# A change to a kernel

A Trainium2 kernel in raw Bass. Each change is traced through the code before it is run; then its result is given, and at the end why.

## The inputs

From the reference program:

~~~python
D_MODEL = 2048
BATCH = 1
SEQ = 256
DEPTH = 1
S5_WIDTH = D_MODEL // 2
S5_GROUP = 16
S5_GROUPS = S5_WIDTH // S5_GROUP
S5_STATE = 64
S5_DT_MIN = 0.001
S5_DT_MAX = 0.1
DN_HEADS = 8
DN_DK = 128
DN_DV = 128
DN_QK_WIDTH = DN_HEADS * DN_DK
DN_V_WIDTH = DN_HEADS * DN_DV
DN_CONV = 4
DN_CHUNK = 64
DN_DT_MIN = 0.001
DN_DT_MAX = 0.1
FFN_DIM = 5632
FFN_CONV = 3
NORM_EPS = 1e-6
OFF_U = S5_WIDTH
OFF_QKV = OFF_U + 2 * DN_QK_WIDTH + DN_V_WIDTH
OFF_Z = OFF_QKV + DN_V_WIDTH
OFF_BETA = OFF_Z + DN_HEADS
OFF_ALPHA = OFF_BETA + DN_HEADS
OFF_GS = OFF_ALPHA + D_MODEL
N_IN = OFF_GS + D_MODEL
SPLITS = [OFF_U, OFF_QKV, OFF_Z, OFF_BETA, OFF_ALPHA, OFF_GS]
GRID_W = 64
CTX_LEN = 256
D_MIX = D_MODEL
D_ATTN = D_MIX // 2
D_RWKV = D_MIX - D_ATTN
HEAD_DIM = 64
N_HEADS_A = D_ATTN // HEAD_DIM
N_KV_HEADS = 4
GQA_GROUP = N_HEADS_A // N_KV_HEADS
WINDOW = 128
BLOCK = 128
BAND = BLOCK + 2 * WINDOW
ROPE_BASE = 10000.0
RWKV_HEAD = 64
N_HEADS_R = D_RWKV // RWKV_HEAD
def setup_inputs(seed=0):
    out = dict(first_inputs(seed))
    for name, value in second_inputs(seed + 1).items():
        if name != "x":
            out[name + "_2"] = value
    return out
def setup_inputs(seed=0):
    import zlib
    import numpy as np
    out = dict(_drawn_inputs(seed))
    spreads = {}
    factors = {'mix_norm_w': 4.271,
     's5_log_dt': 38.352,
     's5_a_re': 64.0,
     's5_a_im': 38.128,
     's5_b_re': 52.584,
     's5_b_im': 54.912,
     's5_c_re': 53.32,
     's5_c_im': 53.736,
     'dn_norm_w': 8.0,
     'ffn_norm_w': 3.855,
     'final_norm_w': 2.742,
     'ada_b_2': 2.781,
     'norm1_g_2': 5.249,
     'norm2_g_2': 26.113,
     'attn_sink_2': 8.0,
     'w_up_2': 13.557,
     'k_k_2': 200.0,
     'k_a_2': 5.173,
     'lnx_g_2': 172.43,
     'lnx_b_2': 200.0,
     'w0_2': 3.664}
    for name, (base, spread) in spreads.items():
        noise = np.random.default_rng([zlib.crc32(name.encode()), seed]).standard_normal(out[name].shape)
        drawn = base * np.exp(spread * noise) if base else spread * noise
        out[name] = jnp.asarray(drawn.astype(out[name].dtype))
    for name, factor in factors.items():
        out[name] = (out[name] * factor).astype(out[name].dtype)
    return out
~~~

## The kernel

This version passes the check below. Parts that the changes do not touch are left out, as marked.

~~~python
import concourse.bass as bass
from concourse import mybir
from contextlib import ExitStack
import numpy as np
F32 = mybir.dt.float32
F32R = mybir.dt.float32r
U32 = mybir.dt.uint32
ALU = mybir.AluOpType
ACT = mybir.ActivationFunctionType
AX = mybir.AxisListType
ds = bass.ds
P = 128
# ... lines 13 to 33 left out
    def did(self, name):
        assert self.names[self.k % len(self.names)] == name, (self.names[self.k % len(self.names)], name)
        self.k += 1
        return self.sem
    def at(self, i, name):
        return self.sem, i * len(self.names) + (self.names.index(name) + 1)
    def before(self, i, bodies=1):
# ... lines 41 to 55 left out
PARAMS = [("mix_norm", 16), ("ffn_norm", 16), ("final_norm", 16), ("a_re", 32), ("a_im", 32),
          ("log_dt", 32), ("s5_d", 8), ("conv", 96), ("dn_norm", 1), ("a_log", 1), ("dt_bias", 1),
          ("ffn_conv", 264), ("ada_b", 96), ("norm1", 16), ("norm2", 16), ("final2", 16),
          ("sink", 16), ("ts_prev", 28), ("ts_next", 28), ("w0", 16), ("a0", 16), ("k_k", 8),
# ... lines 60 to 65 left out
def program(nc, d):
    ctx = ExitStack()
    with ctx:
# ... lines 69 to 73 left out
        def steps(name, names):
            return Steps(sem(name), names.split())
# ... lines 76 to 158 left out
        po = [ctx.enter_context(nc.psum_tensor(f"po{n}", [P, 512], F32)) for n in range(4)]
        pa = [ctx.enter_context(nc.psum_tensor(f"pa{n}", [P, 512], F32)) for n in range(4)]
# ... lines 161 to 167 left out
        na = steps("na", "sq0 sq1 sq2 sq3 sqrt")
        nv = steps("nv", "var rec h0 h1 h2 h")
        np_ = steps("np_", "sum")
        sa = steps("split_act", "hi0 hi1 hi2 hi3")
        sv = steps("split_dve", "lo0 lo1 lo2 lo3")
# ... lines 173 to 196 left out
        def products(pe, rnd, k, tiles, bank, act_hi, act_lo, first, last, turn=None):
# ... lines 198 to 237 left out
        def norm_pe(pe, n):
# ... lines 239 to 242 left out
            mm.then_inc(np_.did("sum"), 1)
        def norm_dve(dve, n, w, out, x=x):
            dve.wait_ge(*np_.at(n, "sum"))
# ... lines 246 to 275 left out
        def freed(phase, i, per, o, r_off=0):
# ... lines 277 to 280 left out
        def settle(eng):
            eng.sem_inc(settled, 1)
# ... lines 283 to 290 left out
        cva = steps("cva", "silu")
# ... lines 292 to 294 left out
        s5ca = steps("s5_coef_act", "dt mag sin half")
        s5cv = steps("s5_coef_dve", "p1 p2 done")
        s5t = steps("s5_turns", "f0 f1 f2")
        s5g = steps("s5_trig", "sp sn hs sq cos")
        s5v = steps("s5_v", "c0 c1 c2 c3 v0 v1 v2 zr zi x0 x1 x2")
        s5_bu, s5_read, s5_sum, s5_gelu = sem("s5_bu"), sem("s5_read"), sem("s5_sum"), sem("s5_gelu")
        gate_done = sem("gate_done")
        una, unp = steps("unit_act", q_names([f"sq{p}" for p in range(8)] + ["sqrt"])), \
            steps("unit_pe", q_names([f"sum{p}" for p in range(8)] + [f"bc{p}" for p in range(8)]))
        unv = steps("unit_dve", q_names(["zero one hot s0 s1 eps rec"] + [f"mul{p}" for p in range(8)]))
        rwa = steps("rows_act", "beta exp ln ea egc kdec cols")
        rwv = steps("rows_dve", "neg g gc kdec")
        rwp = steps("rows_pe", "cols")
        dna = steps("dn_a", q_names(["e1 bv"] + [f"vn{c}" for c in range(NCH)] + ["sq o"]))
        dnv = steps("dn_v", q_names(["df kb el qg kg kd em at aqm aq init"]
                                    + [f"ur{c} st{c}" for c in range(NCH)] + ["var"]))
        dnp = steps("dn_p", q_names(["eg be gc kt kk kq vt"] + [f"ks{c} vn{c} o{c} st{c}" for c in range(NCH)] + ["sum"]))
        dn_wide = sem("dn_wide")
        dnta, dntv = steps("dn_tail_a", "sqrt"), steps("dn_tail_v", "rec o1 o2")
# ... lines 314 to 316 left out
        glu_v = steps("glu_v", "out")
        mrg_v, mrg_a, mrg_lo = steps("mrg_v", "sum"), sem("mrg_hi"), sem("mrg_lo")
# ... lines 319 to 628 left out
        def unit_act(act):
            for p in range(8):
                act.wait_ge(conv_read, 16)
                if p >= 2:
                    act.wait_ge(*unp.at(0, f"sum{p - 2}"))
# ... lines 634 to 641 left out
        def unit_pe(pe):
            yield
            for p in range(8):
# ... lines 645 to 652 left out
                mm.then_inc(unp.did(f"sum{p}"), 1)
# ... lines 654 to 669 left out
        def unit_dve(dve):
# ... lines 671 to 676 left out
            dve.tensor_reduce(n_s[S], ident[S, 0:8], AX.X, ALU.add).then_inc(unv.did("s0"), 1)
            dve.wait_ge(*unv.at(0, "s0"))
            dve.tensor_scalar(n_s[S], n_s[S], float(P) - 1.0, 1.0, ALU.mult, ALU.add).then_inc(unv.did("s1"), 1)
# ... lines 680 to 684 left out
            dve.wait_ge(*unv.at(0, "s1"))
# ... lines 686 to 819 left out
        def narrow(bank, first=0):
# ... lines 821 to 823 left out
        def blocks_pe(pe, n, sets, k, outs, lhs, rhs):
            settle(pe)
# ... lines 826 to 898 left out
        def dn_act(act, i):
# ... lines 900 to 905 left out
            act.wait_ge(*dnp.at(i, "vt"))
# ... lines 907 to 949 left out
        def dn_dve(dve, i):
# ... lines 951 to 981 left out
            dve.tensor_tensor(i_a[:], b4(0), i_a[:], ALU.mult).then_inc(dnv.did("at"), 1)
# ... lines 983 to 1005 left out
            dve.wait_ge(*dnp.at(i, "sum"))
            dve.tensor_scalar(d_nr[:], b2(0), 1.0 / P, EPS, ALU.mult, ALU.add).then_inc(dnv.did("var"), 1)
            yield
        def dn_pe(pe, i):
# ... lines 1010 to 1032 left out
            each(lambda a, t, m, s: pe.transpose(pa[3][:, m], v[:, a, s], ident[:]), "vt")
# ... lines 1034 to 1064 left out
            pe.matmul(pa[0][:], ones[:], d_qg[:], start=True, stop=True).then_inc(dnp.did("sum"), 1)
# ... lines 1066 to 1113 left out
                    if i == 0 and t == late:
                        pe.wait_ge(branch_lo, 2)
                    if late <= t < 24 + late:
                        next(glu)
                    what, b = DN_ADA.get(i * DN_TURNS + t, (None, 0))
                    if what == "chunk":
                        if b % 4 == 0:
                            pe.wait_ge(ada_read, b // 4)
                        ada_chunk(pe, b, po[3])
                    if what == "columns":
                        ada_columns(pe, b, ada_row_d, po[3])
        xc = sb("xc", [KD, T], A0 + 32)
        T2 = 2 * T
        zkv = sb("zkv", [16, T2], A0 + 32)
        zk, zv = zkv[:, 0:8, :], zkv[:, 8:16, :]
        zl = sb("zl", [2, T2], A0 + 64)
        kv = sb("kv", [4, T2], A0 + 68)
        zg = sb("zg", [2, T], A0 + 76)
        zr = sb("zr", [8, T], A0)
        q = sb("q", [8, T], A0 + 8)
        ts0 = sb("ts0", [28], A0 + 78)
        AT = A0 + 78.25
        t_cos = sb("t_cos", [T], AT)
        t_sin = sb("t_sin", [T], AT + 1)
        t_perm = sb("t_perm", [P], AT + 2)
        t_rot = sb("t_rot", [T], AT + 2.5)
        t_band = sb("t_band", [2, T2], AT + 3.5)
        t_dg = sb("t_dg", [4, P], AT + 7.5)
        t_st = [sb(f"t_st{e}", [4, 4], AT + 9.5 + e / 16) for e in range(2)]
        t_v = sb("t_v", [4, T], A0 + 16)
        t_s = [sb(f"t_s{e}", [4, T2], H0 + 8 * e) for e in range(2)]
        t_pt = sb("t_pt", [4, 4, P], H0 + 16)
        def pair(name, shape, offset, size):
            return [sb(f"{name}{e}", shape, offset + e * size) for e in range(2)]
        R2, R3, R4, RAW = A0 + 16, A0 + 68, A0 + 78.25, 32
        k_s, k_a, k_kd = pair("k_s", [T], H0, 1), pair("k_a", [T], H0 + 2, 1), pair("k_kd", [T], H0 + 4, 1)
        k_cs, k_gi, k_gp = pair("k_cs", [T], H0 + 6, 1), pair("k_gi", [T], H0 + 8, 1), pair("k_gp", [T], H0 + 10, 1)
        k_nt = pair("k_nt", [4, C], H0 + 8, 1)
        k_x, k_bo = k_s[0], k_a[0]
        k_bh, k_kh = pair("k_bh", [T], H0 + 12, 1), pair("k_kh", [T], H0 + 14, 1)
        j_a = {x: pair(f"j_a_{x}", [4, C], H0 + 16 + 2 * n, 1) for n, x in enumerate("cl")}
        j_inv = {x: pair(f"j_inv_{x}", [4, C], H0 + 20 + 2 * n, 1) for n, x in enumerate("cl")}
        j_p, j_work = pair("j_p", [4, C], 76, 1), pair("j_work", [4, C], 78, 1)
        k_ah, k_g = pair("k_ah", [4, T], H0 + 24, 4), pair("k_g", [4, T], R2, 4)
        k_vt = sb("k_vt", [8, P], R2 + 8)
        k_rh = pair("k_rh", [2, T], R2 + 12, 2)
        k_bk = pair("k_bk", [2, 8, P], RAW, 8)
        k_nv = pair("k_nv", [4, 2, P], 16, 4)
        k_ab, k_ak = pair("k_ab", [2, 4, C], 24, 2), pair("k_ak", [2, 4, C], 60, 2)
        k_masks = sb("k_masks", [11, C], R3)
        k_bd = sb("k_bd", [P], R3 + 2.75)
        k_w = sb("k_w", [4, P], R3 + 3.25)
        k_vs = sb("k_vs", [T], R3 + 5.25)
        k_st = pair("k_st", [P], R3 + 6.25, 0.5)
        k_rst, k_nrm, k_gt = (sb(n, [T], R4 + o) for o, n in enumerate(("k_rst", "k_nrm", "k_gt")))
        k_bv = sb("k_bv", [2, T], R4 + 3)
        k_y, k_ln = sb("k_y", [T], R4 + 5), sb("k_ln", [T], R4 + 6)
        k_kk = sb("k_kk", [T2], R4 + 7)
        k_u = [sb("k_u0", [P], R3 + 7.25), sb("k_u1", [P], R4 + 9)]
        k_S, k_ur = pair("k_S", [P], 84.5, 0.5), pair("k_ur", [P], 85.5, 0.5)
        o_hi = sb("o_hi", [KD, T], H0, F32R)
        o_lo = sb("o_lo", [KD, T], H0 + 16, F32R)
        def order(e):
            return range(NCH) if e == 0 else range(NCH - 1, -1, -1)
        xc_in = sem("xc_in")
        att_in, rwk_in = sem("att_in"), sem("rwk_in")
        k_up_in, k_gate_in = sem("k_up_in"), sem("k_gate_in")
        rop = steps("rope_pe", "rot")
        rov = steps("rope_dve", "sin cos add")
        vtp, vta = sem("att_v_pe"), sem("att_v_act")
        asp, asv = steps("att_s_pe", "s0 s1 s2 s3"), steps("att_s_dve", "s0 s1 s2 s3 m0 m1 m2 m3 c n d")
        aea, agv = steps("att_e_act", "p0 p1 p2 p3 e"), steps("att_g_dve", "den r g0 g1 g2 g3")
        atp, ata = steps("att_t_pe", "t0 t1 t2 t3 o"), steps("att_t_act", "t0 t1 t2 t3 o")
        low_a = sem("low_act")
        PERIOD = ("O C V C P O V C V O P C V C O V P C V C P V O C P V C P V C P V C P V C P").split()
        def by_chunk(first, per_chunk, x):
            out = []
            for s in range(NCH):
                for n in per_chunk(s, x == "l" and s == NCH - 1, x == "c" and s == 0):
                    out += [n.format(e=e, s=s) if "{e}" in n else n.format(s=s) for e in range(2)]
# ... lines 1194 to 1201 stand in the diff
                          + lat(x, "rh0 rh1 bo2 ") + "kq sq im0 im1 nt0 nt1 " + lat(x, "ab0 ab1 ak0 ak1 ") + "eps "
                          + lat(x, "bv ") + "rec kk") for x in "cl"}
        ch_p = {x: steps(f"ch_p_{x}", by_chunk([], lambda s, end, zero: ([] if zero else ["ks{e}_{s}"]) + ["u{e}_{s}"]
                         + ["d{e}_{s}"], x)) for x in "cl"}
        ch_a = {x: steps(f"ch_a_{x}", by_chunk([], lambda s, end, zero: ["u{e}_{s}"], x)) for x in "cl"}
        ch_v = {x: steps(f"ch_v_{x}", " ".join(
            ("" if x == "c" and s == 0 else f"ur0_{s} ur1_{s} ")
            + ("" if x == "l" and s == NCH - 1 else "sa0_0 sa1_0" if x == "c" and s == 0
               else f"sa0_{s} sa1_{s} sb0_{s} sb1_{s}") for s in range(NCH))) for x in "cl"}
        po_p, po_a, po_v = steps("po_p", "mean gate var"), steps("po_a", "y0 gt sq sqrt"), \
            steps("po_v", "y1 yc eps rec n1 n2 add out")
        k0a, k0v, k0p = steps("k0_act", "sqrt"), steps("k0_dve", "kq sq eps rec kk"), steps("k0_pe", "sum")
        X, I, inv_bank = (pa[2], po[2]), (pa[0], po[0], pa[1], po[1]), (pa[3], po[3])
        j_done = [(sem(f"jinv_pe{e}"), sem(f"jinv_dve{e}")) for e in range(2)]
        jinv = {x: [j_done[0] + ((j_a[x][0][:], j_work[0][:], j_inv[x][0][:], j_p[0][:]), (inv_bank[0], inv_bank[0]), "tt"),
                    j_done[1] + ((j_a[x][1][:], j_inv[x][1][:], j_work[1][:], j_p[1][:]), (inv_bank[1], inv_bank[1]), "t")] for x in "cl"}
        def mix_scales(dve, link, row, scale, g):
            link(dve.scalar_tensor_tensor(nscale[:, row, :], scale, 1.0, pcol(g, 0, KD), ALU.add, ALU.mult))
        def project2(pe):
            def piece(rnd, k, o, half, wide, turn):
                tiles = [(s, half * 8 + s) for s in range(8)]
                if not wide:
                    return products(pe, rnd, k, tiles, o % 4, h_hi, h_lo, half == 0, half == 1, turn)
                if turn is not None:
                    pe.wait_ge(free[o % 4], turn)
                pe.wait_ge(lo_ready, rnd * 8 + k + 1)
                for n, (s, t) in enumerate(tiles):
                    hi, lo = (w[:, k % 4, s * P:s * P + P] for w in (w_hi, w_lo))
                    for w, part in ((lo, 0), (hi, 1), (hi, 0)):
                        mm = pe.matmul(po[o % 4][:].rearrange("p (s t) -> p s t", s=2), w, hh[:, ::-1, part, t, :],
                                       start=half == 0 and n == 0 and w is lo,
                                       stop=half == 1 and n == 7 and w is hi and part == 0)
                return mm
            def part(rounds, r_off, wide):
                with pe.Fori(0, rounds) as i:
                    for k in range(8):
                        turn = i + (TURN0["w_in2"] + r_off) if k % 2 == 0 else None
                        piece(i + (ROUND0["w_in2"] + r_off), k, k // 2, k % 2, wide(k // 2), turn).then_inc(used, 1)
            part(5, 0, lambda o: True)
            part(1, 5, lambda o: o < 2)
            under = under_q_pe(pe)
            for r in range(6, 10):
                for k in range(8):
                    turn = r + TURN0["w_in2"] if k % 2 == 0 else None
                    piece(r + ROUND0["w_in2"], k, k // 2, k % 2, False, turn).then_inc(used, 1)
                    next(under)
        def shifted(dve, out, src, n, wide, at, inc):
            if wide:
                out, src = (v.rearrange("p (s t) -> p s t", s=2) for v in (out, src))
                a, b = (slice(None), slice(1, T)), (slice(None), slice(0, T - 1))
            else:
                a, b = (slice(1, T),), (slice(0, T - 1),)
            P0 = (slice(None),)
            dve.tensor_scalar(out, src, ts0[:, n], None, ALU.mult).then_inc(shift_sum, 1)
            dve.wait_ge(shift_sum, at + 1)
            dve.scalar_tensor_tensor(out[P0 + a], src[P0 + b], par[:, ds_of(COL["ts_prev"], n)], out[P0 + a],
                                     ALU.mult, ALU.add).then_inc(shift_sum, 1)
            dve.wait_ge(shift_sum, at + 2)
            dve.scalar_tensor_tensor(out[P0 + b], src[P0 + a], par[:, ds_of(COL["ts_next"], n)], out[P0 + b],
                                     ALU.mult, ALU.add).then_inc(inc, 1)
        shift_sum = sem("shift_sum")
        def ds_of(col, n):
            return ds(n.start + col, 1) if not isinstance(n, slice) else slice(col + n.start, col + n.start + 1)
        ROPE_AT = {0: 0, 2: 1, 9: 2, 11: 3, 13: 4, 15: 5, 18: 6, 21: 7, 24: 8, 27: 9}
        VT_AT = {4: 0, 6: 1}
        def rope_tile(n):
            return kv[:, n, T:T2] if n < 2 else q[:, n - 2, :]
        def under_q_pe(pe):
            for s in range(32):
                if s in ROPE_AT:
                    n = ROPE_AT[s]
                    pe.wait_ge(att_in, 64)
                    pe.wait_ge(*(freed("w_in2", 0, 4, n, 4) if n < 2 else freed("w_in2", (n - 2) // 4, 4, (n - 2) % 4, 6)))
                    pe.wait_ge(*rov.before(n))
                    pe.matmul(pa[0][:, 0:T], t_perm[:], rope_tile(n), start=True, stop=True).then_inc(rop.did("rot"), 1)
                if s in VT_AT:
                    j = VT_AT[s]
                    pe.wait_ge(*freed("w_in2", 0, 4, 2 + j, 4))
                    if j:
                        pe.wait_ge(vta, j)
# ... lines 1282 to 1340 left out
        def att_exp_act(act, b, heads):
            st = t_st[b % 2]
            for n in heads:
# ... lines 1344 to 1393 left out
        def ffn_up_act(act, phase, f, round_act):
            def body(i, rnd, k):
# ... lines 1396 to 1403 left out
                if k % 4 == 3:
                    act.wait_ge(ff_prod, j + (KF * f + 1))
                    settle(act)
# ... lines 1407 to 1465 left out
        def rk_pool(pool):
            def load(j, n, landed):
                pool.dma_start(k_w[:, n:n + 2], d["rk_w"][ds(j, 1), :, n:n + 2, :].rearrange("a p n c -> p (a n) c"))\
                    .then_inc(landed, 16)
            load(0, 0, k_up_in)
            load(0, 2, k_gate_in)
            pool.wait_ge(*pre_p["l"].at(0, "a1"))
            load(1, 0, k_up_in)
            with pool.Fori(1, 7) as j:
                pool.wait_ge(*pre_p["l"].at(j, "a1"))
                settle(pool)
                load(j + 1, 0, k_up_in)
                pool.wait_ge(*po_p.at(j - 1, "gate"))
                settle(pool)
                load(j, 2, k_gate_in)
            pool.wait_ge(*po_p.at(6, "gate"))
            load(7, 2, k_gate_in)
        def woven(**streams):
            for turn in PERIOD:
                stream = streams.get(turn)
                if stream is not None:
                    next(stream, None)
        def phases(eng, prep, inverse, chunk, post):
            def tile(j, q, behind=True):
                woven(C=chunk(eng, j, "c", q), V=inverse(eng, j, "l"), P=prep(eng, j + 1, "c", 1 - q),
                      O=post(eng, j - 1, 1 - q) if behind else None)
                woven(C=chunk(eng, j, "l", q), V=inverse(eng, j + 1, "c"), P=prep(eng, j + 1, "l", 1 - q))
            woven(P=prep(eng, 0, "c", 0))
            woven(V=inverse(eng, 0, "c"), P=prep(eng, 0, "l", 0))
            tile(0, 0, False)
            with eng.Fori(0, 3) as i:
                tile(i * 2 + 1, 1)
                tile(i * 2 + 2, 0)
            woven(C=chunk(eng, 7, "c", 1), V=inverse(eng, 7, "l"), O=post(eng, 6, 0))
            woven(C=chunk(eng, 7, "l", 1))
            woven(O=post(eng, 7, 1))
        def slot(x, q):
            return 2 * q + (x == "l")
        def inv_no(j, x):
            return j * 2 + (x == "l")
        def cols_of(x):
            return slice(off(x), off(x) + T)
        def two(bank, first=0):
            return bank[:, first:first + T].rearrange("p (n c) -> p n c", n=2)
        def first_unit(j, x):
            return isinstance(j, int) and j == 0 and x == "c"
        def prep_pe(pe, j, x, q):
            A, V, Q = pre_a[x], pre_v[x], pre_p[x]
            H, U = cols_of(x), slot(x, q)
            pe.wait_ge(k_up_in, j * 16 + 16)
            if x == "l":
                pe.wait_ge(*pre_v["c"].at(j, "kk"))
            elif not first_unit(j, x):
                pe.wait_ge(*pre_v["l"].at(j - 1, "kk"))
            settle(pe)
            for n, name in enumerate("sa"):
                for e in range(2):
                    pe.matmul(I[e][:, n * T:n * T + T], k_w[half(e), n, :], zl[half(e), n, H], start=True, stop=True)\
                      .then_inc(Q.did(f"{name}{e}"), 1)
            yield
            pe.wait_ge(*V.at(j, "vs"))
            behind = x == "c" and not (isinstance(j, int) and j < 2)
            if behind:
                pe.wait_ge(*po_a.at(j - 2, "gt"))
            for n in range(2):
                mm = pe.transpose(I[2][:, n * P:n * P + P], k_vs[:, n * P:n * P + P], ident[:])
            mm.then_inc(Q.did("vt"), 1)
            yield
            for e in range(2):
                pe.wait_ge(*V.at(j, f"kh{e}"))
                if e:
                    pe.wait_ge(*A.at(j, "vt"))
                elif behind:
                    pe.wait_ge(*po_v.at(j - 2, "eps"))
                for m, src in enumerate((k_bh, k_kh)):
                    for n in range(2):
                        o = (2 * m + n) * P
                        mm = pe.transpose(I[3 - e][:, o:o + P], src[e][:, n * P:n * P + P], ident[:])
                mm.then_inc(Q.did(f"bk{e}"), 1)
                yield
            def here(v, a, n, r):
                o = n * P + r * C
                if any(v is w for w in k_ah):
# ... lines 1549 to 1555 stand in the diff
                        for e in range(2):
                            a = e ^ swap
                            o = (2 * a + n) * C
                            mm.append(pe.matmul(bank[e][half(r), o:o + C], here(w[e], a, n, r), here(m[e], a, n, r),
                                                start=True, stop=True))
                return mm
            pe.wait_ge(*V.at(j, "ah1"))
# ... lines 1563 to 1571 stand in the diff
                mm.then_inc(Q.did(f"nt{e}"), 1)
# ... lines 1573 to 1581 stand in the diff
                        for e in range(2):
# ... lines 1583 to 1603 stand in the diff
            pe.wait_ge(*A.at(j, "nv0"))
            pe.matmul(I[2][:, 0:T], k_bd[:], k_nrm[:], start=True, stop=True).then_inc(Q.did("sum"), 1)
            if x == "l":
                pe.wait_ge(*A.at(j, "nv1"))
                pe.matmul(I[3][:, 0:T], k_bd[:], k_bo[:], start=True, stop=True).then_inc(Q.did("bonus"), 1)
            yield
            yield
        def prep_act(act, j, x, q):
            A, V, Q = pre_a[x], pre_v[x], pre_p[x]
            U = slot(x, q)
            B = slice(2 * U, 2 * U + 2)
            for n, (out, col) in enumerate(((k_s, "w0"), (k_a, "a0"))):
                for e in range(2):
                    act.wait_ge(*Q.at(j, f"a{e}"))
                    settle(act)
                    act.activation(out[e][:], I[e][:, n * T:n * T + T], ACT.Sigmoid,
                                   bias=par[:, ds(j + (COL[col] + 8 * e), 1)]).then_inc(A.did(f"{'sa'[n]}{e}"), 1)
            yield
            act.wait_ge(*Q.at(j, "vt"))
            act.activation(k_vt[:, B], two(I[2]), ACT.Copy).then_inc(A.did("vt"), 1)
            for e in range(2):
                act.wait_ge(*V.at(j, f"sm{e}"))
                act.activation(k_gi[e][:], k_cs[e][:], ACT.Exp, scale=DECAY).then_inc(A.did(f"gi{e}"), 1)
                act.activation(k_gp[e][:], k_gp[e][:], ACT.Exp, scale=-DECAY).then_inc(A.did(f"gp{e}"), 1)
                act.activation(k_g[e][:, U], k_cs[e][:], ACT.Exp, scale=-DECAY).then_inc(A.did(f"g{e}"), 1)
                yield
                act.wait_ge(*Q.at(j, f"bk{e}"))
                act.activation(k_bk[e][:, :, B], I[3 - e][:].rearrange("p (m n c) -> p m n c", m=2, n=2), ACT.Copy)\
                   .then_inc(A.did(f"bk{e}"), 1)
            yield
            yield
            yield
            for e in range(2):
                act.wait_ge(*Q.at(j, f"nv{e}"))
                act.activation(k_nv[e][:, U], two(I[2 + e]), ACT.Copy).then_inc(A.did(f"nv{e}"), 1)
            yield
            act.wait_ge(*V.at(j, "eps"))
            act.activation(k_nrm[:], k_nrm[:], ACT.Sqrt).then_inc(A.did("sqrt"), 1)
            yield
        def prep_dve(dve, j, x, q):
            A, V, Q = pre_a[x], pre_v[x], pre_p[x]
            H, U = cols_of(x), slot(x, q)
            def then(ins, name):
                ins.then_inc(V.did(name), 1)
                dve.wait_ge(*V.at(j, name))
            def signal(ins, name):
                ins.then_inc(V.did(name), 1)
            def scale(name, e=0):
                return par[:, ds(j + (COL[name] + 8 * e), 1)]
            def tile(v, h=H):
                return v[:, ds(j, 1), h].rearrange("p a t -> p (a t)")
            zr_j = tile(zr, slice(0, T))
            signal(dve.tensor_copy(k_vs[:], tile(zv)), "vs")
            yield
            for e in range(2):
                dve.wait_ge(*A.at(j, f"s{e}"))
                s, b = (k_s[e][:], k_cs[e][:]) if e == 0 else (k_s[e][:, ::-1], k_cs[e][:, ::-1])
                then(dve.tensor_tensor_scan(b, k_rst[:], s, 0.0, ALU.mult, ALU.add), f"cs{e}")
                signal(dve.tensor_tensor(k_gp[e][:], k_cs[e][:], k_s[e][:], ALU.subtract), f"sm{e}")
                dve.wait_ge(*A.at(j, f"a{e}"))
                then(dve.tensor_scalar(k_kd[e][:], k_a[e][:], 1.0, scale("k_a"), ALU.subtract, ALU.mult), f"t{e}")
                then(dve.scalar_tensor_tensor(k_kd[e][:], k_kd[e][:], 1.0, tile(zk), ALU.add, ALU.mult), f"kd{e}")
                then(dve.tensor_tensor(k_bh[e][:], k_kk[:, H], k_a[e][:], ALU.mult), f"b0{e}")
                dve.wait_ge(*A.at(j, f"gi{e}"))
                signal(dve.tensor_tensor(k_bh[e][:], k_bh[e][:], k_gi[e][:], ALU.mult), f"b1{e}")
                signal(dve.tensor_tensor(k_kh[e][:], k_kd[e][:], k_gi[e][:], ALU.mult), f"kh{e}")
                dve.wait_ge(*A.at(j, f"gp{e}"))
                signal(dve.tensor_tensor(k_ah[e][:, U], k_kk[:, H], k_gp[e][:], ALU.mult), f"ah{e}")
                if x == "l":
                    bo = k_bo if e == 0 else k_x
                    signal(dve.scalar_tensor_tensor(bo[:], k_kd[e][:], scale("r_k"), zr_j, ALU.mult, ALU.mult), f"bo{e}")
                yield
            if x == "l":
                for e in range(2):
                    dve.wait_ge(*A.at(j, f"g{e}"))
                    signal(dve.tensor_tensor(k_rh[e][:, q], zr_j, k_g[e][:, U], ALU.mult), f"rh{e}")
                dve.wait_ge(*V.at(j, "bo1"))
                signal(dve.tensor_tensor(k_bo[:], k_bo[:], k_x[:], ALU.add), "bo2")
            if x == "c":
                other, raw_k, kk_col = cols_of("l"), tile(zk, cols_of("l")), scale("k_k")
# ... lines 1684 to 1692 left out
            for e in range(2):
                dve.wait_ge(*Q.at(j, f"im{e}"))
                signal(dve.tensor_tensor(j_a[x][e][:], narrow(I[e]), all4(6), ALU.mult), f"im{e}")
            for e in range(2):
                m = 6 + 2 * e
                dve.wait_ge(*Q.at(j, f"nt{e}"))
                signal(dve.tensor_tensor(k_nt[e][:], narrow(I[2 + e]), all4(m), ALU.mult), f"nt{e}")
            yield
            if x == "l":
                for e in range(2):
                    m = 7 + 2 * e
                    dve.wait_ge(*Q.at(j, f"ab{e}"))
                    signal(dve.tensor_tensor(k_ab[e][:, q], narrow(I[e]), all4(m), ALU.mult), f"ab{e}")
            yield
            if x == "l":
                for e in range(2):
                    m = 7 + 2 * e
                    dve.wait_ge(*Q.at(j, f"ak{e}"))
                    signal(dve.tensor_tensor(k_ak[e][:, q], narrow(I[e]), all4(m), ALU.mult), f"ak{e}")
            dve.wait_ge(*Q.at(j, "sum"))
            signal(dve.tensor_scalar(k_nrm[:], I[2][:, 0:T], 1e-12, None, ALU.max), "eps")
            if x == "l":
                dve.wait_ge(*Q.at(j, "bonus"))
                signal(dve.tensor_tensor(k_bv[:, q], I[3][:, 0:T], tile(zv), ALU.mult), "bv")
# ... lines 1717 to 1721 left out
        def inverse_pe(pe, j, x):
            yield
            pe.wait_ge(j_done[1][1], inv_no(j, x) * 17 + 3)
            settle(pe)
# ... lines 1726 to 1732 left out
        def inverse_dve(dve, j, x):
            dve.wait_ge(*pre_v[x].at(j, "im1"))
# ... lines 1735 to 1741 left out
        def chunk_pe(pe, j, x, q):
            A, V, Q = ch_a[x], ch_v[x], ch_p[x]
            U = slot(x, q)
            for s in range(NCH):
# ... lines 1746 to 1753 left out
                if not zero:
                    for e in range(2):
# ... lines 1756 to 1758 left out
                        pe.matmul(X[e][half(c % 2), 0:P], k_ah[e][:, U, c * C:c * C + C], k_S[e][:],
                                  start=True, stop=True).then_inc(Q.did(f"ks{e}_{s}"), 1)
                yield
                for e in range(2):
# ... lines 1763 to 1768 left out
                    settle(pe)
# ... lines 1770 to 1773 left out
                    mm.then_inc(Q.did(f"u{e}_{s}"), 1)
                yield
                for e in range(2):
# ... lines 1777 to 1783 left out
                    if x == "l":
                        o = slice(T + c * C, T + c * C + C)
                        pe.matmul(X[e][:, o], k_S[e][:], k_rh[e][:, q, c * C:c * C + C], start=True, stop=False)
# ... lines 1787 to 1791 left out
                    mm.then_inc(Q.did(f"d{e}_{s}"), 1)
# ... lines 1793 to 1802 left out
        def chunk_dve(dve, j, x, q):
            V, Q = ch_v[x], ch_p[x]
            U = slot(x, q)
            for s in range(NCH):
                zero, end = x == "c" and s == 0, x == "l" and s == NCH - 1
                if not zero:
                    for e in range(2):
                        c = order(e)[s]
                        r, n = half(c % 2), c // 2
                        dve.wait_ge(*Q.at(j, f"ks{e}_{s}"))
# ... lines 1813 to 1817 left out
                for e in range(2):
# ... lines 1819 to 1823 left out
                    dve.wait_ge(*Q.at(j, f"d{e}_{s}"))
# ... lines 1825 to 1837 left out
        def post_pe(pe, j, q):
            yield
            pe.wait_ge(*po_v.at(j, "y1"))
            settle(pe)
            pe.matmul(I[3][:, 0:T], k_bd[:], k_y[:], start=True, stop=True).then_inc(po_p.did("mean"), 1)
            pe.wait_ge(k_gate_in, j * 16 + 16)
            pe.matmul(I[2][:, 0:T], k_w[:, 2, :], zg[:, 0, :], start=True, stop=False)
            pe.matmul(I[2][:, 0:T], k_w[0:32, 3, :], zg[0:32, 1, :], start=False, stop=True)\
# ... lines 1846 to 1848 left out
            pe.matmul(I[3][:, 0:T], k_bd[:], k_ln[:], start=True, stop=True).then_inc(po_p.did("var"), 1)
            yield
        def post_act(act, j, q):
# ... lines 1852 to 1855 left out
            act.activation(k_gt[:], I[2][:, 0:T], ACT.Copy).then_inc(po_a.did("gt"), 1)
# ... lines 1857 to 1863 left out
        def post_dve(dve, j, q):
# ... lines 1865 to 1875 left out
            dve.scalar_tensor_tensor(k_y[:], I[3][:, 0:T], -1.0 / 64, k_y[:], ALU.mult, ALU.add).then_inc(po_v.did("yc"), 1)
            yield
            dve.wait_ge(*po_p.at(j, "var"))
            dve.tensor_scalar(k_ln[:], I[3][:, 0:T], 1.0 / 64, 64e-5, ALU.mult, ALU.add).then_inc(po_v.did("eps"), 1)
# ... lines 1880 to 1890 left out
        def first_keys_dve(dve):
# ... lines 1892 to 1894 left out
            dve.wait_ge(*k0p.at(0, "sum"))
# ... lines 1896 to 1932 left out
        def block2_act(act, round_act):
# ... lines 1934 to 1940 left out
            def on_kv(i, rnd, k):
                if k % 2:
                    act.wait_ge(used, rnd * 8 + k + 1)
                    settle(act)
# ... lines 1945 to 2061 left out
        def block2_pe(pe):
# ... lines 2063 to 2082 left out
            pe.matmul(pa[2][:, 0:T], k_bd[:], k_nrm[:], start=True, stop=True).then_inc(k0p.did("sum"), 1)
# ... lines 2084 to 2092 left out
        def chunk_rows(name, per=1):
# ... lines 2094 to 2165 left out
        def _(act):
# ... lines 2167 to 2194 left out
            def on_qkv(i, rnd, k):
                def silu(o):
                    act.wait_ge(*freed("w_in", i, 4, o, 2))
                    settle(act)
# ... lines 2199 to 2220 left out
            def on_merge(i, rnd, k):
                act.wait_ge(*mrg_v.at(i * 8 + k, "sum"))
                o = ds(i * 8 + k, 1)
                settle(act)
# ... lines 2225 to 2236 left out
        def _(dve):
# ... lines 2238 to 2301 left out
            def on_merge(i, rnd, k):
# ... lines 2303 to 2309 left out
                dve.tensor_tensor(g, g, sg[:, 1, :], ALU.add).then_inc(mrg_v.did("sum"), 1)
# ... lines 2311 to 2386 left out
    same = (t[:, None] // C) == (t[None, :] // C)
# ... lines 2388 to 2392 left out
    before = same & (t[:, None] < t[None, :])
# ... lines 2394 to 2404 left out
    two = np.arange(16)
# ... lines 2406 to 2427 left out
    one = lambda v: np.pad(np.asarray(v, f32)[:, None], ((0, P - len(v)), (0, 0)))
# ... lines 2429 to 2457 left out
def block2_layout(a, out, parts):
# ... lines 2459 to 2465 left out
    heads = [h for j in range(8) for h in ((j, 4 + j) if j < 4 else (4 + j, 8 + j))]
    q_cols = np.concatenate([np.arange(64) + 64 * h for h in heads])
# ... lines 2468 to 2486 left out
    parts.update({
        "ada_b": cols(g["ada_b"][0]), "norm1": cols(g["norm1_g"][0]), "norm2": cols(g["norm2_g"][0]),
        "final2": cols(g["final_norm_g"]), "sink": np.tile(g["attn_sink"][0][heads], (P, 1)),
        "ts_prev": ts(g["ts_prev"][0]), "ts_next": ts(g["ts_next"][0]),
        "w0": np.concatenate([cols(g["w0"][0, e]) for e in range(2)], 1),
        "a0": np.concatenate([cols(g["a0"][0, e]) for e in range(2)], 1),
# ... lines 2493 to 2497 left out
    same = (t[:, None] // C) == (t[None, :] // C)
# ... lines 2499 to 2525 left out
~~~

## The check

Each version is built for the chip and then run in the instruction-level simulator with its race detector on. The run must end, and the outputs must be finite and agree with the reference within bounds. A version can fail by a data race, a semaphore race, a deadlock, NaN or inf, wrong values, a read of memory that it has not written, or a refusal by the build. The simulator fills memory that was never written with NaN and refuses most reads of bytes that still belong to an earlier tile.

## Change 1, to the kernel above

~~~diff
--- before.py
+++ after.py
@@ -1194,8 +1194,8 @@
             return " ".join(first + out)
         def lat(x, names):
             return names if x == "l" else ""
-        pre_p = {x: steps(f"pre_p_{x}", "s0 s1 a0 a1 vt bk0 bk1 hd im0 im1 nt0 nt1 hv nv0 nv1 "
-                          + lat(x, "bh ab0 ab1 kh ak0 ak1 ") + "sum " + lat(x, "bonus")) for x in "cl"}
+        pre_p = {x: steps(f"pre_p_{x}", "s0 s1 a0 a1 vt bk0 bk1 im0 im1 nt0 nt1 nv0 nv1 "
+                          + lat(x, "ab0 ab1 ak0 ak1 ") + "sum " + lat(x, "bonus")) for x in "cl"}
         pre_a = {x: steps(f"pre_a_{x}", "s0 s1 a0 a1 vt gi0 gp0 g0 bk0 gi1 gp1 g1 bk1 nv0 nv1 sqrt") for x in "cl"}
         pre_v = {x: steps(f"pre_v_{x}", "vs " + " ".join(f"cs{e} sm{e} t{e} kd{e} b0{e} b1{e} kh{e} ah{e} " + lat(x, f"bo{e} ")
                                                         for e in range(2))
@@ -1549,7 +1549,8 @@
                     return v[half(a), U, o:o + C]
                 return v[half(a), q, o:o + C] if any(v is w for w in k_rh) else v[half(a), o:o + C]
             def heads(swap, bank, w, m):
-                settle(pe)
+                if not swap:
+                    settle(pe)
                 for n in range(2):
                     for r in range(2):
                         mm = []
@@ -1563,9 +1564,9 @@
             pe.wait_ge(*A.at(j, "a1"))
             heads(0, I[0:2], (k_bh[0], k_ah[1]), (k_ah[0], k_bh[1]))
             pe.wait_ge(*A.at(j, "bk1"))
-            heads(0, I[2:4], k_kh, k_ah)[1].then_inc(Q.did("hd"), 1)
-            yield
-            pe.wait_ge(*Q.at(j, "hd"))
+            heads(0, I[2:4], k_kh, k_ah)
+            yield
+            settle(pe)
             for e, mm in enumerate(heads(1, I[0:2], (k_bh[0], k_ah[1]), (k_ah[0], k_bh[1]))):
                 mm.then_inc(Q.did(f"im{e}"), 1)
             for e, mm in enumerate(heads(1, I[2:4], k_kh, k_ah)):
@@ -1573,9 +1574,8 @@
             yield
             pe.wait_ge(*V.at(j, "nt1"))
             for swap in range(2):
-                if swap:
-                    pe.wait_ge(*Q.at(j, "hv"))
-                settle(pe)
+                if not swap:
+                    settle(pe)
                 for a in range(2):
                     for n in range(2):
                         mm = []
@@ -1583,21 +1583,17 @@
                             r, o = half(e ^ swap), n * P + 64 * a
                             mm.append(pe.matmul(I[2 + e][r, o:o + 64], k_nt[e][r, 2 * a + n, :],
                                                 k_vt[r, 2 * U + n, half(a)], start=True, stop=True))
-                if swap == 0:
-                    mm[1].then_inc(Q.did("hv"), 1)
             for e in range(2):
                 mm[e].then_inc(Q.did(f"nv{e}"), 1)
             if x == "l":
                 pe.wait_ge(*V.at(j, "rh1"))
-                heads(0, I[0:2], k_bh, k_rh)[1].then_inc(Q.did("bh"), 1)
-                pe.wait_ge(*Q.at(j, "bh"))
+                heads(0, I[0:2], k_bh, k_rh)
                 for e, mm in enumerate(heads(1, I[0:2], k_bh, k_rh)):
                     mm.then_inc(Q.did(f"ab{e}"), 1)
             yield
             if x == "l":
                 pe.wait_ge(*V.at(j, "ab1"))
-                heads(0, I[0:2], k_kh, k_rh)[1].then_inc(Q.did("kh"), 1)
-                pe.wait_ge(*Q.at(j, "kh"))
+                heads(0, I[0:2], k_kh, k_rh)
                 for e, mm in enumerate(heads(1, I[0:2], k_kh, k_rh)):
                     mm.then_inc(Q.did(f"ak{e}"), 1)
             pe.wait_ge(*V.at(j, "sq"))
~~~

### Trace

1. The diff, hunk by hunk.
   - Hunk 1 drops the names `hd` and `hv` from `pre_p["c"]` and `pre_p["l"]`, and `bh` and `kh` from `pre_p["l"]`, so the step counts shrink.
   - Hunk 2 makes `heads(swap, ...)` call `settle(pe)` only when `swap` is 0.
   - Hunk 3 drops the increment `hd` on the last matmul into `I[2:4]` and turns its wait into `settle(pe)`, ahead of the swapped matmuls into `I[0:2]` and then `I[2:4]`.
   - Hunk 4 drops the `hv` wait between the two `swap` trips of the `nv` matmuls into `I[2]`, `I[3]`, and the second trip's `settle`.
   - Hunk 5 drops the `hv` increment, and the `bh` and `kh` increments and waits between the two `heads` calls into `I[0:2]`.

2. Semaphore counts. `at` gives `i * len(self.names) + (self.names.index(name) + 1)`. `did` asserts that names are met in order. The old "c" list is s0 s1 a0 a1 vt bk0 bk1 hd im0 im1 nt0 nt1 hv nv0 nv1 sum, 16 names. The new one has 14. The old "l" list has 16 + 6 + 1 = 23 names, the new one 14 + 4 + 1 = 19. At j = 0, `im0` of "c" was value 9 and becomes 8; at j = 3 it becomes 3 * 14 + 8 = 50. At j = 7, `sum` of "c" becomes 112.
   The emitted order in `prep_pe` is s0 s1 a0 a1, vt, bk0, bk1, im0 im1, nt0 nt1, nv0 nv1, for "l" ab0 ab1 ak0 ak1, then sum, and for "l" bonus. That matches the new list. The printed waits of other engines on these steps all go through `at`. No printed line outside the diff names a dropped step. The counting holds.

3. Could the missing increments deadlock? Every removed wait was PE waiting on its own earlier increment, and both sides left together. What remains has its increment: `nt1` from DVE, `bk1` from ACT, `rh1` and `ab1` from DVE. No cycle is added.

4. Do consumers still wait for all eight matmuls into a bank? `im0` sits on the last matmul of the swapped call with e = 0. The Trainium skill (TensorE: Matmul & The Clock Gate) states that matmuls start and complete in program order, row tiles included, and that one increment on the last tile is sound. So DVE's read through `narrow(I[e])` after `im{e}` follows the unswapped products of bank e as well. The same holds for `nv`, `ab` and `ak`. The readers' side closes.

5. What did the removed waits separate on PE itself? In `heads`, `a = e ^ swap`, `o = (2 * a + n) * C`, and the operands are taken by `here(..., a, n, r)`, which returns `v[half(a), ...]`. With 64-partition halves, a = 0 reads partitions 0-63 and a = 1 partitions 64-127: two row tiles. The output is `bank[e][half(r), o:o + C]`, so r picks the column tile.
   - `heads(0, I[0:2], ...)`: e = 0 puts row tile 0 into bank `I[0]`, columns from 0 and 64; e = 1 puts row tile 64 into `I[1]`, columns from 128 and 192.
   - `heads(1, I[0:2], ...)`: e = 0 puts row tile 64 into `I[0]`, columns from 128 and 192; e = 1 puts row tile 0 into `I[1]`.
   Within one call each bank belongs to one row tile. Between the two calls the owner of each bank changes. The bytes are disjoint; the bank is not.

6. Is that change of owner ordered in the "l" part after hunk 5? `heads(0, I[0:2], k_bh, k_rh)` issues eight matmuls and `heads(1, ...)` follows at once, with neither a wait nor a `settle` between. The last pair of the first call (n = 1, r = 1) is row tile 0 into `I[0][64:128]` and row tile 64 into `I[1][64:128]`. The next pair (n = 0, r = 0) is row tile 64 into `I[0][0:64]` and row tile 0 into `I[1][0:64]`. Two matmuls later (r = 1) row tile 64 writes `I[0][64:128]`, the quadrants just written by row tile 0.
   Does queue order suffice? The skill page on PSUM quotes that different row tiles are not able to access the same PSUM bank at the same time, and that software must synchronise them; two such writes into one bank × quadrant raise the collision error. The TensorE page has different row tiles overlapping in flight, starting about 4 ns apart. In-order ends do not keep them apart. This pair is unordered.

7. The `kh` pair has the same shape: `heads(0, I[0:2], k_kh, k_rh)`, then the swapped call with nothing between.

8. The `nv` pair: `r = half(e ^ swap)` is the row range of both operands, and the output is `I[2 + e][r, o:o + 64]`, so row tile and output half both change with swap. On swap 0, bank `I[2]` is written from rows 0-63 into partitions 0-63; on swap 1 from rows 64-127 into partitions 64-127. The bank is shared and the quadrants differ. The guide's sentence speaks of the bank; the measured collision was in one bank × quadrant. This place is weaker than step 6.

9. The `im` place. Between `heads(0, I[0:2])` and `heads(1, I[0:2])` stand eight matmuls into `I[2:4]`, and now `settle(pe)`. The body of `settle` is `eng.sem_inc(settled, 1)`. By the PSUM page a sequencer increment waits only for dispatch, not completion, so that line is no fence. For `I[2:4]`, eight matmuls into `I[0:2]` intervene. Distance makes overlap less likely there, yet no wait orders it.

10. Does another wait close step 6? Ahead of it stands only `pe.wait_ge(*V.at(j, "rh1"))`, before both calls. DVE's next signal, `ab`, comes after both. Nothing else lies between them, and it happens for every j in 0..7 in "l". Elsewhere the unit keeps one row tile per bank: the `s`/`a` products write `I[e]` from `k_w[half(e), ...]`.

11. Weighing. Counts, readers and deadlock close. The open places are bank writes by two row tiles with no semaphore between, plainest at `bh` and `kh`, present on every schedule. As bytes are disjoint, values would stay right if the check ignored banks per row tile, which is the remaining chance. The forecast is a race reported as a PSUM bank conflict between PE writes, met first in the earliest `prep_pe` tiles.

Verdict before the run: it fails with a data race (chance of passing: 33 in 100).

### Result

The version failed with a data race.

~~~text
PsumBankConflict: PSUM bank conflict (core 0): PE WRITE(pa0) and the earlier PE WRITE(pa0) both use PSUM bank 4, partitions 0-31, and nothing orders them: the earlier instruction is PE instruction #15128 and engine PE is only synchronized with PE instructions through #15123. PSUM collision: two Tensor Engine matmuls from different row tiles (stationary operands at SBUF partitions 0 and 64, tiling mode 64x64) write the same PSUM bank quadrant (partitions 0-63 and 0-63) without ordering. The PE array runs different row tiles of one tiling mode concurrently; on trn2 this is NRT error 1004 (PSUM_COLLISION) at 4 or more fp32 columns per matmul and silently wrong sums at 1-2 columns.
Prior Instruction I-19595 :  PE Matmult out=[dt.float32@pa0_set+64:[[512, 64], [1, 64]]] in=[dt.float32@k_ah0_179_set+128:[[1024, 64], [1, 64]], dt.float32@k_bh0_163_set+128:[[256, 64], [1, 64]]] start_tensor_calc=True stop_tensor_calc=True tile_size=(64, 64) tile_position=(0, 0) 
Current Instruction I-19610 :  PE Matmult out=[dt.float32@pa0_set+128:[[512, 64], [1, 64]]] in=[dt.float32@k_ah0_179_set+65536:[[1024, 64], [1, 64]], dt.float32@k_bh0_163_set+16384:[[256, 64], [1, 64]]] start_tensor_calc=True stop_tensor_calc=True tile_size=(64, 64) tile_position=(64, 0) 
~~~

## Why change 1 failed

Another version passed the same check. Against the failing version (the hunks that bear on the fault; one other is left out):

~~~diff
--- before.py
+++ after.py
@@ -1194,8 +1194,8 @@
             return " ".join(first + out)
         def lat(x, names):
             return names if x == "l" else ""
-        pre_p = {x: steps(f"pre_p_{x}", "s0 s1 a0 a1 vt bk0 bk1 im0 im1 nt0 nt1 nv0 nv1 "
-                          + lat(x, "ab0 ab1 ak0 ak1 ") + "sum " + lat(x, "bonus")) for x in "cl"}
+        pre_p = {x: steps(f"pre_p_{x}", "s0 s1 a0 a1 vt bk0 bk1 hd0 hd1 im0 im1 nt0 nt1 nv0 nv1 "
+                          + lat(x, "bh ab0 ab1 kh ak0 ak1 ") + "sum " + lat(x, "bonus")) for x in "cl"}
         pre_a = {x: steps(f"pre_a_{x}", "s0 s1 a0 a1 vt gi0 gp0 g0 bk0 gi1 gp1 g1 bk1 nv0 nv1 sqrt") for x in "cl"}
         pre_v = {x: steps(f"pre_v_{x}", "vs " + " ".join(f"cs{e} sm{e} t{e} kd{e} b0{e} b1{e} kh{e} ah{e} " + lat(x, f"bo{e} ")
                                                         for e in range(2))
@@ -1562,13 +1561,14 @@
                 return mm
             pe.wait_ge(*V.at(j, "ah1"))
             pe.wait_ge(*A.at(j, "a1"))
-            heads(0, I[0:2], (k_bh[0], k_ah[1]), (k_ah[0], k_bh[1]))
+            heads(0, I[0:2], (k_bh[0], k_ah[1]), (k_ah[0], k_bh[1]))[1].then_inc(Q.did("hd0"), 1)
             pe.wait_ge(*A.at(j, "bk1"))
-            heads(0, I[2:4], k_kh, k_ah)
-            yield
-            settle(pe)
+            heads(0, I[2:4], k_kh, k_ah)[1].then_inc(Q.did("hd1"), 1)
+            yield
+            pe.wait_ge(*Q.at(j, "hd0"))
             for e, mm in enumerate(heads(1, I[0:2], (k_bh[0], k_ah[1]), (k_ah[0], k_bh[1]))):
                 mm.then_inc(Q.did(f"im{e}"), 1)
+            pe.wait_ge(*Q.at(j, "hd1"))
             for e, mm in enumerate(heads(1, I[2:4], k_kh, k_ah)):
                 mm.then_inc(Q.did(f"nt{e}"), 1)
             yield
@@ -1587,13 +1587,15 @@
                 mm[e].then_inc(Q.did(f"nv{e}"), 1)
             if x == "l":
                 pe.wait_ge(*V.at(j, "rh1"))
-                heads(0, I[0:2], k_bh, k_rh)
+                heads(0, I[0:2], k_bh, k_rh)[1].then_inc(Q.did("bh"), 1)
+                pe.wait_ge(*Q.at(j, "bh"))
                 for e, mm in enumerate(heads(1, I[0:2], k_bh, k_rh)):
                     mm.then_inc(Q.did(f"ab{e}"), 1)
             yield
             if x == "l":
                 pe.wait_ge(*V.at(j, "ab1"))
-                heads(0, I[0:2], k_kh, k_rh)
+                heads(0, I[0:2], k_kh, k_rh)[1].then_inc(Q.did("kh"), 1)
+                pe.wait_ge(*Q.at(j, "kh"))
                 for e, mm in enumerate(heads(1, I[0:2], k_kh, k_rh)):
                     mm.then_inc(Q.did(f"ak{e}"), 1)
             pe.wait_ge(*V.at(j, "sq"))
~~~

The message names the `im` pair, where `pe.wait_ge(*Q.at(j, "hd"))` became `settle(pe)`. I-19595 reads `k_bh0+128`, `k_ah0+128` and writes `pa0+64`: `heads(0, I[0:2], ...)` with e=0, a=0, n=1, r=0, since `o = (2 * a + n) * C` = 64. I-19610 writes `pa0+128`: `heads(1, ...)` with a=1, n=0, r=0, from partition 64. Both write bank `pa0`, partitions 0-63, from different row tiles. The printed line of `settle`, `eng.sem_inc(settled, 1)`, waits for no completion.

The deciding rule is in the message and the PSUM skill page: different row tiles of one tiling mode must not write one bank quadrant unordered. In the old kernel the `hd` wait, on the last matmul of the second call, covered both earlier calls, as matmuls complete in program order.

The repair's `hd0` and its wait cure the reported pair, `hd1` the `I[2:4]` pair, `bh` and `kh` the later pairs. These are real orderings. By the PSUM page's measurement overlapping writes raise error 1004 on a chip. For the reported pair eleven matmuls of `heads` stand between, so overlap there is less likely, and no chip run is shown; the `bh` and `kh` pairs have three between matching writes, a stronger hazard, also not run.

The trace in hindsight. The forecast was right, and steps 5, 6 and 9 carried it, but the place ranked first was not the one reported. `k_ah0+128` means U = 0, so `slot` gives x = "c", where `bh` and `kh` do not exist: the pair is step 9's.

Step 10, "Elsewhere the unit keeps one row tile per bank", is too broad as worded: the `im` calls of step 9 also put row tiles 0 and 64 into `I[0]`. Step 11, "plainest at `bh` and `kh`", is not what was met first.

The message supports step 9's reading of `settle`. Step 8's doubt is settled for the checker: the passing version keeps the `nv` trips without `hv`. The chip is not run there. The passing version has no `bh` or `kh` fault.

To carry over. When a change removes a PE wait on its own matmuls, work out for each pair of calls which row tile writes which PSUM bank and quadrant; where row tiles of one tiling mode differ in one bank quadrant, a completion wait or an explicit drain is needed even with disjoint columns and other matmuls between.
